# Stick-breaking attention on the Vector engine: masked keep logits formed two heads at a time, with their own buffers and semaphore

A Trainium2 kernel in raw Bass, reviewed for correctness before it was run.

## The reference

~~~python
import math
import jax, jax.numpy as jnp
from jax import lax
import numpy as np
D_MODEL = 1024
BATCH = 1
SEQ = 256
DEPTH = 2
HEAD_DIM = 64
A_HEADS = D_MODEL // (4 * HEAD_DIM)
B_HEADS = D_MODEL // (2 * HEAD_DIM)
C_HEADS = D_MODEL // HEAD_DIM
A_QK = A_HEADS * 2 * HEAD_DIM
A_VW = A_HEADS * 2 * HEAD_DIM
B_W = B_HEADS * HEAD_DIM
C_W = C_HEADS * HEAD_DIM
EVEN_SPLITS = (A_QK, 2 * A_QK, 2 * A_QK + A_VW, 2 * A_QK + A_VW + B_W,
               2 * A_QK + A_VW + 2 * B_W, 2 * A_QK + A_VW + 3 * B_W)
EVEN_IN = 2 * A_QK + A_VW + 3 * B_W + B_HEADS
EVEN_OUT = A_VW + B_W
N_GROUPS = 4
N_EXPERTS = 8
TOP_K = 2
D_EXPERT = D_MODEL // 2
ROPE_THETA = 10000.0
Q_BLOCK = 128
RMS_EPS = 1e-6
FORGET_BIAS = 3.0
MAX_POS_OFFSET = 1024
kernel_name = 'hybrid_diff_fox_stickbreak_hmoe'
def rms_norm(x, g):
    xf = x.astype(jnp.float32)
    y = xf * lax.rsqrt(jnp.mean(xf * xf, axis=-1, keepdims=True) + RMS_EPS)
    return (y * g.astype(jnp.float32)).astype(x.dtype)
def rope(x, positions):
    d = x.shape[-1]
    half = d // 2
    inv = ROPE_THETA ** (-2.0 * jnp.arange(half, dtype=jnp.float32) / d)
    ang = positions.astype(jnp.float32)[..., None] * inv
    cos = jnp.cos(ang)[:, :, None, :]
    sin = jnp.sin(ang)[:, :, None, :]
    xf = x.astype(jnp.float32)
    x1, x2 = xf[..., :half], xf[..., half:]
    return jnp.concatenate([x1 * cos - x2 * sin, x2 * cos + x1 * sin], axis=-1).astype(x.dtype)
def causal_mask(i0, i1, strict):
    t = jnp.arange(i0, i1)[:, None]
    s = jnp.arange(i1)[None, :]
    return (t > s) if strict else (t >= s)
def sweep_query_blocks(block_fn, seq):
    return jnp.concatenate([block_fn(i0, i0 + Q_BLOCK) for i0 in range(0, seq, Q_BLOCK)], axis=1)
def diff_fox_mixer(h, positions, w_in, b_f, qn_a, kn_a, lam, subln_g, qn_b, kn_b, w_out, layer_idx):
    bsz, seq, _ = h.shape
    scale = HEAD_DIM ** -0.5
    proj = h @ w_in
    qa, ka, va, qb, kb, vb, fb = jnp.split(proj, list(EVEN_SPLITS), axis=-1)
    qa = rope(rms_norm(qa.reshape(bsz, seq, 2 * A_HEADS, HEAD_DIM), qn_a), positions)
    ka = rope(rms_norm(ka.reshape(bsz, seq, 2 * A_HEADS, HEAD_DIM), kn_a), positions)
    qa = qa.reshape(bsz, seq, A_HEADS, 2, HEAD_DIM)
    ka = ka.reshape(bsz, seq, A_HEADS, 2, HEAD_DIM)
    va = va.reshape(bsz, seq, A_HEADS, 2 * HEAD_DIM)
    lambda_init = 0.8 - 0.6 * math.exp(-0.3 * layer_idx)
    lam32 = lam.astype(jnp.float32)
    lam_full = (jnp.exp(jnp.sum(lam32[0] * lam32[1])) - jnp.exp(jnp.sum(lam32[2] * lam32[3]))
                + lambda_init)
    def diff_block(i0, i1):
        s = jnp.einsum('bqhcd,bkhcd->bhcqk', qa[:, i0:i1], ka[:, :i1]).astype(jnp.float32) * scale
        p = jax.nn.softmax(jnp.where(causal_mask(i0, i1, False), s, -jnp.inf), axis=-1)
        w = (p[:, :, 0] - lam_full * p[:, :, 1]).astype(va.dtype)
        return jnp.einsum('bhqk,bkhe->bqhe', w, va[:, :i1])
    o_a = sweep_query_blocks(diff_block, seq)
    o_a = rms_norm(o_a, subln_g) * (1.0 - lambda_init)
    qb = rms_norm(qb.reshape(bsz, seq, B_HEADS, HEAD_DIM), qn_b)
    kb = rms_norm(kb.reshape(bsz, seq, B_HEADS, HEAD_DIM), kn_b)
    vb = vb.reshape(bsz, seq, B_HEADS, HEAD_DIM)
    log_f = jax.nn.log_sigmoid((fb + b_f).astype(jnp.float32))
    cum_f = jnp.transpose(jnp.cumsum(log_f, axis=1), (0, 2, 1))
    def fox_block(i0, i1):
        s = (jnp.einsum('bqhd,bkhd->bhqk', qb[:, i0:i1], kb[:, :i1]).astype(jnp.float32) * scale
             + (cum_f[:, :, i0:i1, None] - cum_f[:, :, None, :i1]))
        p = jax.nn.softmax(jnp.where(causal_mask(i0, i1, False), s, -jnp.inf), axis=-1)
        return jnp.einsum('bhqk,bkhd->bqhd', p.astype(vb.dtype), vb[:, :i1])
    o_b = sweep_query_blocks(fox_block, seq)
    o = jnp.concatenate([o_a.reshape(bsz, seq, A_VW), o_b.reshape(bsz, seq, B_W)], axis=-1)
    return o @ w_out
def stick_breaking_mixer(h, w_in, w_out):
    bsz, seq, _ = h.shape
    scale = HEAD_DIM ** -0.5
    q, k, v = jnp.split(h @ w_in, 3, axis=-1)
    q = q.reshape(bsz, seq, C_HEADS, HEAD_DIM)
    k = k.reshape(bsz, seq, C_HEADS, HEAD_DIM)
    v = v.reshape(bsz, seq, C_HEADS, HEAD_DIM)
    def sb_block(i0, i1):
        z = jnp.einsum('bqhd,bkhd->bhqk', q[:, i0:i1], k[:, :i1]).astype(jnp.float32) * scale
        mask = causal_mask(i0, i1, True)
        log_beta = jax.nn.log_sigmoid(z)
        log_keep = jnp.where(mask, jax.nn.log_sigmoid(-z), 0.0)
        later = lax.cumsum(log_keep, axis=3, reverse=True) - log_keep
        a = jnp.where(mask, jnp.exp(log_beta + later), 0.0).astype(v.dtype)
        return jnp.einsum('bhqk,bkhd->bqhd', a, v[:, :i1])
    o = sweep_query_blocks(sb_block, seq)
    return o.reshape(bsz, seq, C_W) @ w_out
def hier_moe(h, w_gr, b_gr, w_er, b_er, w1, w3, w2):
    bsz, seq, d = h.shape
    hf = h.reshape(bsz * seq, d)
    g_prob = jax.nn.softmax((hf @ w_gr + b_gr).astype(jnp.float32), axis=-1)
    g_w, g_idx = lax.top_k(g_prob, 1)
    g_onehot = jax.nn.one_hot(g_idx[:, 0], N_GROUPS, dtype=jnp.float32)
    e_all = (jnp.einsum('nd,gde->nge', hf, w_er) + b_er).astype(jnp.float32)
    e_logits = jnp.einsum('nge,ng->ne', e_all, g_onehot)
    e_w, e_idx = lax.top_k(jax.nn.softmax(e_logits, axis=-1), TOP_K)
    e_w = e_w / jnp.sum(e_w, axis=-1, keepdims=True)
    within = jnp.einsum('nk,nke->ne', e_w, jax.nn.one_hot(e_idx, N_EXPERTS, dtype=jnp.float32))
    gate = ((g_onehot * g_w)[:, :, None] * within[:, None, :]).astype(h.dtype)
    y = jnp.zeros_like(hf)
    for g in range(N_GROUPS):
        hid = (jax.nn.silu(jnp.einsum('nd,edf->nef', hf, w1[g]))
               * jnp.einsum('nd,edf->nef', hf, w3[g]))
        y = y + jnp.einsum('nef,efd->nd', hid * gate[:, g, :, None], w2[g])
    return y.reshape(bsz, seq, d)
def setup_inputs(seed: int = 0) -> dict:
    key = jax.random.key(seed)
    ks = jax.random.split(key, 32)
    f32 = jnp.float32
    def nrm(k, shape, s):
        return jax.random.normal(k, shape, f32) * s
    n_even = (DEPTH + 1) // 2
    n_odd = DEPTH // 2
    D = D_MODEL
    positions = (jnp.arange(SEQ, dtype=jnp.int32)[None, :]
                 + jax.random.randint(ks[2], (BATCH, 1), 0, MAX_POS_OFFSET, dtype=jnp.int32))
    return {
        'x': nrm(ks[0], (BATCH, SEQ, D), 1.0),
        'c': nrm(ks[1], (BATCH, D), 1.0),
        'positions': positions,
        'mod_w': nrm(ks[3], (DEPTH, D, 6 * D), 0.5 * D ** -0.5),
        'mod_b': nrm(ks[4], (DEPTH, 6 * D), 0.02),
        'norm1_g': 1.0 + nrm(ks[5], (DEPTH, D), 0.02),
        'norm2_g': 1.0 + nrm(ks[6], (DEPTH, D), 0.02),
        'ev_w_in': nrm(ks[7], (n_even, D, EVEN_IN), D ** -0.5),
        'ev_b_f': FORGET_BIAS + nrm(ks[8], (n_even, B_HEADS), 0.5),
        'ev_qn_a': 1.0 + nrm(ks[9], (n_even, HEAD_DIM), 0.02),
        'ev_kn_a': 1.0 + nrm(ks[10], (n_even, HEAD_DIM), 0.02),
        'ev_lam': nrm(ks[11], (n_even, 4, HEAD_DIM), 0.1),
        'ev_subln_g': 1.0 + nrm(ks[12], (n_even, 2 * HEAD_DIM), 0.02),
        'ev_qn_b': 1.0 + nrm(ks[13], (n_even, HEAD_DIM), 0.02),
        'ev_kn_b': 1.0 + nrm(ks[14], (n_even, HEAD_DIM), 0.02),
        'ev_w_out': nrm(ks[15], (n_even, EVEN_OUT, D), EVEN_OUT ** -0.5),
        'od_w_in': nrm(ks[16], (n_odd, D, 3 * C_W), D ** -0.5),
        'od_w_out': nrm(ks[17], (n_odd, C_W, D), C_W ** -0.5),
        'moe_w_gr': nrm(ks[18], (DEPTH, D, N_GROUPS), D ** -0.5),
        'moe_b_gr': nrm(ks[19], (DEPTH, N_GROUPS), 0.01),
        'moe_w_er': nrm(ks[20], (DEPTH, N_GROUPS, D, N_EXPERTS), D ** -0.5),
        'moe_b_er': nrm(ks[21], (DEPTH, N_GROUPS, N_EXPERTS), 0.01),
        'moe_w1': nrm(ks[22], (DEPTH, N_GROUPS, N_EXPERTS, D, D_EXPERT), D ** -0.5),
        'moe_w3': nrm(ks[23], (DEPTH, N_GROUPS, N_EXPERTS, D, D_EXPERT), D ** -0.5),
        'moe_w2': nrm(ks[24], (DEPTH, N_GROUPS, N_EXPERTS, D_EXPERT, D), D_EXPERT ** -0.5),
    }
def reference(x, c, positions, mod_w, mod_b, norm1_g, norm2_g, ev_w_in, ev_b_f, ev_qn_a, ev_kn_a,
              ev_lam, ev_subln_g, ev_qn_b, ev_kn_b, ev_w_out, od_w_in, od_w_out, moe_w_gr, moe_b_gr,
              moe_w_er, moe_b_er, moe_w1, moe_w3, moe_w2):
    c_act = jax.nn.silu(c)
    for l in range(DEPTH):
        mod = c_act @ mod_w[l] + mod_b[l]
        shift1, scale1, gate1, shift2, scale2, gate2 = [m[:, None, :] for m in jnp.split(mod, 6, axis=-1)]
        h = rms_norm(x, norm1_g[l]) * (1.0 + scale1) + shift1
        if l % 2 == 0:
            e = l // 2
            mix = diff_fox_mixer(h, positions, ev_w_in[e], ev_b_f[e], ev_qn_a[e], ev_kn_a[e], ev_lam[e],
                                 ev_subln_g[e], ev_qn_b[e], ev_kn_b[e], ev_w_out[e], l)
        else:
            o = l // 2
            mix = stick_breaking_mixer(h, od_w_in[o], od_w_out[o])
        x = x + gate1 * mix
        h = rms_norm(x, norm2_g[l]) * (1.0 + scale2) + shift2
        x = x + gate2 * hier_moe(h, moe_w_gr[l], moe_b_gr[l], moe_w_er[l], moe_b_er[l],
                                 moe_w1[l], moe_w3[l], moe_w2[l])
    return x
_drawn_inputs = setup_inputs
def setup_inputs(seed=0):
    import zlib
    import numpy as np
    out = dict(_drawn_inputs(seed))
    spreads = {}
    factors = {'norm1_g': 6.726,
     'norm2_g': 3.399,
     'ev_qn_a': 8.0,
     'ev_kn_a': 8.0,
     'ev_lam': 2.701,
     'ev_subln_g': 8.0,
     'ev_qn_b': 8.0,
     'ev_kn_b': 8.0,
     'moe_b_gr': 8.0,
     'moe_b_er': 6.251}
    for name, (base, spread) in spreads.items():
        noise = np.random.default_rng([zlib.crc32(name.encode()), seed]).standard_normal(out[name].shape)
        drawn = base * np.exp(spread * noise) if base else spread * noise
        out[name] = __import__('jax').numpy.asarray(drawn.astype(out[name].dtype))
    for name, factor in factors.items():
        out[name] = (out[name] * factor).astype(out[name].dtype)
    return out
~~~

## The kernel before

This version passed the check below.

Parts that the change does not touch are left out, as marked.

~~~python
import math
from contextlib import ExitStack
import numpy as np
import concourse.bass as bass
from concourse import mybir
ALU = mybir.AluOpType
ACT = mybir.ActivationFunctionType
F32 = mybir.dt.float32
I32 = mybir.dt.int32
AX_X = mybir.AxisListType.X
P = 128
D = 1024
T = 256
TT = T // P
KC = D // P
DEPTH = 2
HD = 64
NHH = 16
GROUPS = 4
EXPERTS = 8
NE = GROUPS * EXPERTS
LOGITS = GROUPS + NE
FE = D // 2
FC = FE // P
SEATS = 32
ROUNDS = T // SEATS
QUADS = NE // 4
COL = 512
RING = 6
IN_UNITS = 6
OUT_UNITS = D // COL
FIRST, GATE1, SECOND, GATE2, NEXT, HIGH = range(6)
MOD_ROWS = ((0, 1), (2,), (3, 4), (5,), (0, 1), (0, 1))
MOD_UNITS = (2, 2, 4, 2, 4, 2)
LOW_ITEMS = 4
GATE_THEN_OUT = [(GATE2, 0), (GATE2, 1), ("out", 0), ("out", 1)]
DENSE_ORDER = [[(FIRST, 0), (FIRST, 1), (HIGH, 0), (HIGH, 1), ("in", 0), ("in", 1), (GATE1, 0), (GATE1, 1)] +
# ... lines 38 to 40 left out
DENSE_UNITS = [len(order) for order in DENSE_ORDER]
MOD_AT = [[[order.index((g, e)) for e in range(MOD_UNITS[g]) if (g, e) in order] for g in range(6)]
          for order in DENSE_ORDER]
IN_AT = [[order.index(("in", u)) for u in range(IN_UNITS)] for order in DENSE_ORDER]
OUT_AT = [[order.index(("out", u)) for u in range(OUT_UNITS)] for order in DENSE_ORDER]
BY_DVE = [[kind in ((GATE1, SECOND) if l else (NEXT,)) for kind, _ in DENSE_ORDER[l]] for l in range(DEPTH)]
PE_UNITS = [DENSE_UNITS[l] - sum(BY_DVE[l]) for l in range(DEPTH)]
EARLY_ITEMS = TT * IN_UNITS // 2
LATE_PARTS = [{0: [(6, 1)], 1: [(7, 0), (7, 1)], 2: [(8, 0), (8, 1)], 3: [(9, 0), (9, 1)],
# ... lines 50 to 53 left out
EXPERT_SLOTS = RING + 2
LATE_SUMS_BANK = 5
PAIR_UNITS = 24
LEAD_CHUNKS = 2
LEAD = LEAD_CHUNKS * FE
GATHERS = 2 + 4
LAST_PAIR = QUADS // 2 - 1
ALONE = (6, 7)
SHARED = 5
LAST_UNITS = list(range(12)) + [u for u in range(12) if u not in ALONE]
LAG = (2, 3)
SECOND_AT = 8
GATE_LOADS_AT = 9
COL_LOADS_AT = 13
ROUTER_LOADS_AT = 15
ALONE_AT = (3, 1)
APART_AT = (4, 4)
SECOND_PART_AT = (12, 2)
SECOND_COLS_AT = (13, 4)
GATE2_AT = ((14, 15), (12, 13))
ADD_SUMS_AT = (17, 1)
NEXT_AHEAD = 4
NEXT_SUMS = {0: 5, 1: 1, 2: 1, 3: 1, 4: 1, 5: 1, 6: 1, 7: 1}
PARTS = ({FIRST: 1, GATE1: 3, SECOND: 4, GATE2: 7}, {FIRST: 5, SECOND: 8, GATE2: 10})
HT_STEPS = 6
O_SQUARE_AT = 11
COPY_FIRST_FROM = 10
O_READY_AT = 13
O_TURN_AT = 14
MIXED_AT = (9, 12, 16)
O_OUT_AT = (15, 14)
QUAD_UNITS = 12
EXPERT_UNITS = QUAD_UNITS * QUADS
LAYER_UNITS = PE_UNITS[0] + EXPERT_UNITS
ATT = P + T
SCALE = HD ** -0.5
EPS = 1e-6
FAR = -1e30
ROPE_THETA = 10000.0
TWO_PI_A = 6.28125
TWO_PI_B = 2.0 ** -10 + 2.0 ** -11 + 2.0 ** -12 + 2.0 ** -13 + 2.0 ** -14 + 2.0 ** -15 + 2.0 ** -16
TWO_PI_C = float(2 * math.pi - TWO_PI_A - TWO_PI_B)
ROUNDER = 1.5 * 2.0 ** 23
PI_BELOW = 3.1415925
EXP_AND_LN = "natural_log_exp_and_others"
FIRST_SLOTS = [0, 1, 2, 3, 4, 5, 0, 1, 2, 3, 4, 5, 0, 1, 2, 0, 1, 3, 4, 2, 5, 0, 1, 3]
FREED = [4, 2, 5, 0, 1, 3]
def occupant(u, slot):
    return max(v for v in range(u) if FIRST_SLOTS[v] == slot)
def plan_slots():
# ... lines 104 to 106 left out
    for l in range(DEPTH):
        units = []
        lead = min(l, 1)
        for u in range(DENSE_UNITS[l]):
            slot = FIRST_SLOTS[u] if l == 0 else RING if u < lead else order[(u - lead) % RING]
# ... lines 112 to 121 left out
DENSE_AT, EXPERT_AT = plan_slots()
SPARE = T
# ... lines 124 to 139 left out
PAIR_FILLS = 16 * PAIR_UNITS // EXPERT_SLOTS
# ... lines 141 to 149 left out
def allocate(nc, ctx):
    m = Machine()
    def sb(name, shape, dt=F32):
        return ctx.enter_context(nc.sbuf_tensor(name, shape, dt))
    def sem(name):
        return ctx.enter_context(nc.semaphore(name))
    m.bank = [ctx.enter_context(nc.psum_tensor(f"bank{i}", [P, COL], F32)) for i in range(8)]
# ... lines 157 to 161 left out
    m.work = sb("work", [P, 8 * COL])
    m.att = sb("att", [P, 6 * ATT])
    m.slots = [m.ring[:, i, :] for i in range(RING)] + [m.work[:, :], m.tokens[:, :]]
    m.x = m.tokens[:, 0:TT * D].rearrange("p (t d) -> p t d", t=TT)
# ... lines 166 to 194 left out
    m.part = m.region[:, 7 * D + SPARE - COL:7 * D + SPARE]
    m.raw = [m.work[:, i * COL:(i + 1) * COL] for i in range(2)]
    m.normed = [m.work[:, (2 + i) * COL:(3 + i) * COL] for i in range(2)]
    m.tmp = m.work[:, 6 * COL:7 * COL]
    m.tmp2 = m.work[:, 7 * COL:8 * COL]
    m.first_b = [m.tmp, m.tmp2]
    m.first_g = m.normed[0][0:KC, 0:P]
    spare = [m.att[:, 2 * D + LOGITS * i:2 * D + LOGITS * (i + 1)] for i in range(2)]
    m.shift_sum, m.bias = spare
    m.logits = m.att[:, 2 * D + 2 * LOGITS:2 * D + 4 * LOGITS].rearrange("p (t n) -> p t n", t=TT)
    m.sc, m.pr, m.pT = ([m.att[:, i * ATT:(i + 1) * ATT] for i in pair] for pair in ((0, 1), (2, 3), (4, 5)))
    m.pT4 = m.pT + [m.h[:, 1, T + i * ATT:T + (i + 1) * ATT] for i in range(2)]
    m.mixed = m.h[:, 0, :].rearrange("p (c t) -> p c t", c=4)
    m.c_col = sb("c_col", [P, KC])
# ... lines 209 to 216 left out
    m.eps = sb("eps", [P, 1])
    m.causal = sb("causal", [P, ATT])
    m.carry = m.causal
    m.strict = sb("strict", [P, ATT])
    m.iota = sb("iota", [P, T])
    m.iota_i = m.raw[0][:, 0:T].bitcast(I32)
    m.head_row = m.h[:, 0, :].rearrange("p (h q) -> p h q", h=8)
    m.pos_i = sb("pos_i", [P, TT], I32)
    m.pos = sb("pos", [P, TT])
    m.inv = sb("inv", [P, HD // 2])
    m.ang = m.normed[0][:, 0:4 * TT * HD // 2].rearrange("p (i t e) -> p i t e", i=4, t=TT)
    m.sub_g = sb("sub_g", [P, 1])
    m.lam_in = m.region[:, 0:4 * HD].rearrange("p (i e) -> p i e", i=4)
    m.lam_t = m.region[:, 4 * HD:6 * HD].rearrange("p (i e) -> p i e", i=2)
    m.lam_s = sb("lam_s", [P, 4])
    m.f_b = sb("f_b", [P, 8])
    m.f_t = sb("f_t", [P, 3, TT, 8])
    m.log_f = sb("log_f", [P, TT, 8])
    m.cum_q = sb("cum_q", [P, TT, 8])
    m.cum_k = m.h[:, 1, 0:T]
    m.log_f2 = m.h[:, 1, T:2 * T].rearrange("p (t h) -> p t h", t=TT)
    m.f_part = m.h[:, 1, 2 * T:3 * T]
    m.sq_sum = sb("sq_sum", [P, 8])
    m.rstd = sb("rstd", [P, 8])
    m.low = sb("low", [P, NHH, TT])
    m.row_sum = sb("row_sum", [P, NHH, TT])
    m.row_inv = sb("row_inv", [P, NHH, TT])
    m.r_w = sb("r_w", [P, DEPTH, KC, LOGITS])
    m.r_b = sb("r_b", [1, DEPTH, LOGITS])
    m.g_pick = sb("g_pick", [P, 3, TT, GROUPS])
    m.e_pick = sb("e_pick", [P, 4, TT, NE])
    m.r_arg = sb("r_arg", [P, TT, GROUPS + 1])
    m.rs = sb("rs", [P, 9, TT])
    m.gate = sb("gate", [P, TT, NE])
    m.sent = sb("sent", [P, TT, NE])
    m.weight = sb("weight", [P, NE])
    m.rank = sb("rank", [P, TT, NE + 4])
    m.most = sb("most", [P, 1])
    m.rounds_f = sb("rounds_f", [P, ROUNDS])
    m.over = sb("over", [P, ROUNDS])
    m.over_i = sb("over_i", [P, ROUNDS], I32)
    m.ring_full = [sem(f"ring_full{i}") for i in range(EXPERT_SLOTS)]
    m.alone_full = sem("alone_full")
    m.low_full = [sem(f"low_full{i}") for i in range(2)]
    m.last_full = sem("last_full")
    m.apart_full = sem("apart_full")
    m.lead_full = sem("lead_full")
    m.ring_used = sem("ring_used")
    m.mod_used = sem("mod_used")
    m.got = {n: sem(f"got_{n}") for n in ("x", "c", "small", "mod_cols", "late_cols", "gate_b", "router")}
    m.stored = sem("stored")
    m.dve_step = sem("dve_step")
    m.act_step = sem("act_step")
    m.pool_step = sem("pool_step")
    names = """low_part low_made low_ready first_b_clear consts eps_ready gate_b_clear f_clear f_pick_ready forget_pe forget_dve rows_ready c_act_done c_ready part_ready gates_summed cols_summed sums_added cols_made cols_ready row_made row_ready
        rstd_done h0_ready h1_ready hT_turned hT_dve hT_act
        proj_done proj_copied var8_ready rstd8_done qk_normed qk_turned qk_copied f_ln f_ready cum_copied
        ang_ready trig_done lam_ready lam_exp
        scored sc_moved sc_ready prob_done w_ready p_turned pT_copied pv_done o_squared o_ready oT_turned oT_copied
        out_done out_moved x_added carry_ready sb_soft sb_arg sb_exp
        router_scaled bias_made bias_ready logits_moved
        x_placed routed r_arg_ready r_exp h_chunked sent_ready ranked over_ready y_ready y1_ready more_loaded"""
    m.s = {n: sem(n) for n in names.split()}
    m.moe = {}
    for l in range(DEPTH):
        for path in ("first", "more"):
            if l and path == "first":
                m.moe[l, path] = m.moe[0, path]
                continue
            m.moe[l, path] = {n: sem(f"{n}_{path}{l}") for n in (
                "sel_made", "gate_made", "gathered", "seated_dve", "seated_act", "silu_done", "hid_ready", "turned", "turned_copied",
                "y_half", "y_copied")}
        for i in range(RING):
            m.moe[l, "more"][f"full{i}"] = sem(f"more_full{i}_{l}")
        m.moe[l, "more"]["used"] = sem(f"more_used_{l}")
        m.moe[l, "end"] = sem(f"moe_end_{l}")
    return m
def wait_used(eng, m, l, path, n, units):
    if path == "first":
        eng.wait_ge(m.ring_used, l * (LAYER_UNITS - EXPERT_UNITS) + PE_UNITS[l] + units + QUAD_UNITS * n)
    else:
        eng.wait_ge(m.moe[l, path]["used"], units + QUAD_UNITS * n)
def expert_unit(m, a, l, quad, u, halves=False):
    which, rest = divmod(u, 4)
    w = a[("moe_w1", "moe_w3", "moe_w2")[which]][l]
    v = w.rearrange("g (s j) (p k) f -> (g s) p j (k f)", s=2, p=P)[bass.ds(quad, 1)]
    if which < 2 or not halves:
        v = v[:, :, rest:rest + 1, :]
    else:
        v = v[:, :, :, rest * D:(rest + 1) * D]
    return v.rearrange("a p j n -> (a p) j n")
def unit_tile(slot, u, halves=False):
    return slot.rearrange("p (j n) -> p j n", j=4 if u >= 8 and halves else 1)
def slot_tall(m, slot):
    return m.slots[slot].rearrange("p (k n) -> p k n", k=4)
def slot_rows(m, slot):
    return m.slots[slot].rearrange("p (k n) -> p k n", k=2)
def slot_pairs(m, slot):
    return m.slots[slot].rearrange("p (k g n) -> p k g n", k=4, g=2)
def slot_wide(m, slot):
    return m.slots[slot].rearrange("p (k n) -> p k n", k=KC)
def program_sync(sp, m, a, out):
    sp.dma_start(m.c_col[:, :], a["c"].rearrange("b (p k) -> (b p) k", k=KC)).then_inc(m.got["c"], 16)
    def dense_source(l, u):
        kind, n = DENSE_ORDER[l][u]
        if kind == "out":
            w = (a["ev_w_out"] if l == 0 else a["od_w_out"])[0]
            return w.rearrange("(k p) n -> p k n", p=P)[:, 4 * n:4 * n + 4, :]
        if kind != "in":
            rows, lo = KC // MOD_UNITS[kind], MOD_ROWS[kind][0] * D
# ... lines 327 to 356 left out
    for l in range(DEPTH):
# ... lines 358 to 394 left out
        for i in range(PAIR_UNITS):
            if i < RING:
                wait_dense(sp, m, l, DENSE_UNITS[l] - RING + i if l else occupant(DENSE_UNITS[0], FREED[i]))
            elif i == RING:
                sp.wait_ge(m.s["x_added"], TT * (2 * l + 1))
            elif i == RING + 1:
                sp.wait_ge(m.s["h_chunked"], TT * (l + 1))
# ... lines 402 to 442 left out
IN_ORDER = [[0, 1, 2, 3, 4, 5], [0, 2, 4, 1, 3, 5]]
def program_pool(pool, m):
# ... lines 445 to 456 left out
    pool.memset(m.pick[:, :, :], 0.0).then_inc(step, 1)
    for tile, value in ((m.upper, 1.0), (m.above, 1.0), (m.causal, 0.0), (m.strict, 0.0)):
        pool.memset(tile[:, :], value).then_inc(step, 1)
    pool.memset(m.f_wide[:, :, :], 0.0).then_inc(m.s["f_clear"], 1)
# ... lines 461 to 468 left out
    for lo in (0, 2 * P):
        mask(m.causal[:, lo:lo + P], [[-1, P]], 1, ALU.is_ge, -FAR).then_inc(done, 1)
        mask(m.strict[:, lo:lo + P], [[-1, P]], 1, ALU.is_gt, FAR).then_inc(done, 1)
    pool.tensor_copy(m.iota[:, :], m.iota_i[:, :]).then_inc(done, 1)
    pool.tensor_copy(m.rounds_f[:, :], m.over_i[:, :]).then_inc(done, 1)
# ... lines 474 to 488 left out
    for b in range(2):
        mask(m.head_row, [[-1, 8], [0, P]], 1, ALU.not_equal, 1.0, base=-64 * b).then_inc(
            step if b == 0 else m.s["rows_ready"], 1)
        pool.wait_ge(step, 17)
    pool.wait_ge(m.s["sc_moved"], NHH)
    pool.memset(m.carry[:, :], 1.0).then_inc(step, 1)
    pool.wait_ge(step, 18)
    for lo, base in ((0, -1), (P, P - 1), (2 * P, -1)):
        mask(m.carry[:, lo:lo + P], [[-1, P]], 1, ALU.is_gt, 0.0, base=base).then_inc(m.s["carry_ready"], 1)
ONES_AND_IDENT = 2
CONSTS = ONES_AND_IDENT + HD // 2 + 2 + 4 + 2 + 4 + 2
# ... lines 500 to 546 left out
LATE_COLS = ((0, SECOND), (1, FIRST), (1, SECOND))
GATE_B_LOADS = 4
FIRST_LOADS = 5
SMALL_LOADS = 9
ROUTER_LOADS = DEPTH * (GROUPS + 3)
def program_tensor(pe, m):
# ... lines 553 to 587 left out
    def add_sums(l):
        pe.wait_ge(s["cols_summed"], l + 1)
        if l == 0:
            pe.wait_ge(s["sc_moved"], NHH)
        out = bank[0 if l == 0 else LATE_SUMS_BANK]
        for j in range(4):
# ... lines 594 to 675 left out
    def turn_qk(j):
# ... lines 677 to 681 left out
        for c in range(4):
            last = pe.transpose(bank[turn_bank(j)][:, c * P:(c + 1) * P], m.normed[j % 2][:, c * P:(c + 1) * P],
                                m.ident[:, :])
        last.then_inc(s["qk_turned"], 1)
# ... lines 686 to 709 left out
    def scores(l, hh):
# ... lines 711 to 723 left out
        if hh >= 2:
            pe.wait_ge(s["sc_moved"] if l == 0 else s["sb_arg"], hh)
        last = {}
        for t, lo, n in ((0, 0, P), (1, P, T)):
# ... lines 728 to 735 left out
        for half in range(2):
            last[half].then_inc(s["scored"], 1)
    def turn_weights(l, w, src, n):
        if w >= 1:
# ... lines 740 to 773 left out
    def turn_half(half):
        for t in range(TT):
            pe.wait_ge(s["o_ready"], TT * half + t + 1)
            o = m.normed[t][:, :] if half == 0 else m.h[:, t, half * COL:(half + 1) * COL]
            for c in range(4):
                last = pe.transpose(bank[o_bank(half, t)][:, c * P:(c + 1) * P], o[:, c * P:(c + 1) * P],
                                    m.ident[:, :])
            last.then_inc(s["oT_turned"], 1)
    def project_out(l, half, i):
# ... lines 783 to 788 left out
        if half == 0 and i >= 2:
            pe.wait_ge(s["out_moved"], 8 * l + i - 1)
        if half == 1 and i < 2:
            pe.wait_ge(s["out_moved"], 8 * l + 3 + i)
        w = slot_tall(m, slot)
        for k in range(4):
# ... lines 795 to 797 left out
            last = pe.matmul(bank[out_bank(half, i)][:, :], chunk[:, t * P:(t + 1) * P],
                             w[:, k, u * COL:(u + 1) * COL], start=(k == 0), stop=(k == 3))
        last.then_inc(s["out_done"] if i < 3 else m.ring_used, 1)
    def attend(l):
        for step in range(NHH + LAG[l] + 1):
            if l == 0 and step == 0:
                project_item(0, EARLY_ITEMS, (0,))
            if step < NHH and step % 2 == 0:
                scores(l, step)
            hh = step - LAG[l]
            w = weights_of(l, hh)
            if w is not None:
                n = 12 * l + w
                if l == 1:
                    pe.wait_ge(s["sb_exp"], w + 1)
                elif w < 4:
                    pe.wait_ge(s["w_ready"], 2 * (w + 1))
# ... lines 815 to 856 left out
    def turn_rows(l):
        pe.wait_ge(s["bias_ready"], l + 1)
        pe.wait_ge(s["part_ready"], PARTS[l][GATE2])
        for t in range(TT):
            pe.wait_ge(s["x_added"], TT * 2 * l + t + 1)
            for k in range(KC):
                last = pe.transpose(row_turned_at(bank, k, t), m.x[:, t, k:D:KC], m.ident[:, :])
# ... lines 864 to 1050 left out
def weights_of(l, hh):
    if not 0 <= hh < NHH:
        return None
    if l == 1:
# ... lines 1055 to 1075 left out
def program_scalar(act, m, a):
# ... lines 1077 to 1083 left out
    def norm_rows(l):
        act.wait_ge(s["x_added"], TT * 2 * l + 1)
        chain.link(fn(m.h[:, 0, :], m.x[:, 0, :], ACT.Square, accum_out=m.sq_sum[:, 0:1]))
        chain.link(inverse_root(m.sq_sum[:, 0:1], m.rstd[:, 0:1], D))
        copy_rows_turned(l, 0, 0)
        act.wait_ge(s["x_added"], TT * 2 * l + 2)
        chain.link(fn(m.h[:, 1, :], m.x[:, 1, :], ACT.Square, accum_out=m.sq_sum[:, 1:2]))
        copy_rows_turned(l, 1, 1)
# ... lines 1092 to 1096 left out
    def norm(n):
        for t in range(TT):
            if n:
                act.wait_ge(s["x_added"], TT * (n - 1) + t + 1)
            else:
                act.wait_ge(m.got["x"], 16)
# ... lines 1103 to 1129 left out
    def copy_item(l, i):
# ... lines 1131 to 1135 left out
        elif l == 0:
            j = 4 * group + i % EARLY_ITEMS
            if j >= 2:
                act.wait_ge(s["qk_normed"], j - 1)
            act.copy(m.raw[j % 2][:, :], b[:, :]).then_inc(s["proj_copied"], 1)
        else:
            out = m.qk[:, 2 * group + u % 3, 2 * half:2 * half + 2, :]
# ... lines 1143 to 1184 left out
    def copy_weights(l, step):
# ... lines 1186 to 1194 left out
        pT = m.pT4[w % 4] if l else m.pT[w % 2]
        act.copy(pT[:, :], bank[2][:, 0:ATT]).then_inc(s["pT_copied"], 1)
    def square_heads():
        act.wait_ge(s["pv_done"], 4)
        for t in range(TT):
            fn(m.normed[t][:, :], bank[o_bank(0, t)][:, :], ACT.Square).then_inc(s["o_squared"], 1)
    def attend_even():
        for step in range(NHH + LAG[0]):
            late_item(0, step)
            if step >= COPY_FIRST_FROM:
                copy_weights(0, step)
            if step < NHH:
                act.wait_ge(s["sc_ready"], 2 * step + 1)
                if step >= 2:
                    if step <= 9 and step % 2:
                        act.wait_ge(s["w_ready"], 2 * (step // 2))
                    elif step <= 9:
                        act.wait_ge(s["p_turned"], min(step // 2, 4))
                    else:
                        act.wait_ge(s["p_turned"], step - 5)
                for t, lo, n in ((0, 0, P), (1, P, T)):
                    if t:
                        act.wait_ge(s["sc_ready"], 2 * step + 2)
                    fn(m.pr[step % 2][:, lo:lo + n], m.sc[step % 2][:, lo:lo + n], ACT.Exp, scale=-1.0,
                       bias=m.low[:, step, t:t + 1], accum_out=m.row_sum[:, step, t:t + 1]).then_inc(
                        s["prob_done"], 1)
# ... lines 1221 to 1228 left out
    def attend_odd():
        for step in range(NHH + LAG[1]):
            late_item(1, step)
            if step < NHH:
                b = step % 2
                act.wait_ge(s["scored"], NHH + step + 1)
                if step >= 2:
                    act.wait_ge(s["sb_arg"], step - 1)
                chain.link(fn(m.sc[b][:, :], bank[b][:, 0:ATT], ACT.Abs, scale=SCALE))
                chain.link(fn(m.sc[b][:, :], m.sc[b][:, :], ACT.Exp, scale=-1.0))
                fn(m.sc[b][:, :], m.sc[b][:, :], ACT.Ln, bias=1.0).then_inc(s["sb_soft"], 1)
            hh = step - 1
            if 0 <= hh < NHH:
                act.wait_ge(s["sb_arg"], hh + 1)
                if hh >= 2:
                    act.wait_ge(s["p_turned"], 12 + hh - 1)
                fn(m.pr[hh % 2][:, :], m.normed[hh % 2][:, 0:ATT], ACT.Exp).then_inc(s["sb_exp"], 1)
            copy_weights(1, step)
            if step in MIXED_AT:
# ... lines 1248 to 1318 left out
def program_vector(dve, m):
    s, bank = m.s, m.bank
    chain = Chain(dve, m.dve_step)
    link = chain.link
    tt, ts, stt = dve.tensor_tensor, dve.tensor_scalar, dve.scalar_tensor_tensor
    def angles():
        link(dve.tensor_copy(m.pos[:, :], m.pos_i[:, :]))
# ... lines 1326 to 1329 left out
        for part in (TWO_PI_A, TWO_PI_B, TWO_PI_C):
            link(stt(ang, turns, -part, ang, ALU.mult, ALU.add))
        link(ts(t, ang, -1.0, None, ALU.mult))
        link(tt(t, t, ang, ALU.max))
        ts(r, t, -1.0, math.pi / 2, ALU.mult, ALU.add).then_inc(s["ang_ready"], 1)
        ts(ang, ang, PI_BELOW, -PI_BELOW, ALU.min, ALU.max).then_inc(s["ang_ready"], 1)
    def lambdas():
        link(tt(m.lam_t[:, :, :], m.lam_in[:, 0:4:2, :], m.lam_in[:, 1:4:2, :], ALU.mult))
        dve.tensor_reduce(m.lam_s[:, 0:2], m.lam_t[:, :, :], AX_X, ALU.add).then_inc(s["lam_ready"], 1)
        dve.wait_ge(s["lam_exp"], 1)
        init = 0.8 - 0.6 * math.exp(-0.3 * 0)
        link(stt(m.lam_s[:, 0:1], m.lam_s[:, 3:4], -init, m.lam_s[:, 2:3], ALU.add, ALU.subtract))
    def mod_part(l, group):
        if l == 1 and group in (FIRST, SECOND):
# ... lines 1344 to 1364 left out
    def sum_mods(l, group, e):
# ... lines 1366 to 1368 left out
        for i in range(4):
# ... lines 1370 to 1376 left out
            else:
                ins = stt(total, w, c, total, ALU.mult, ALU.add)
            if i < 3:
                link(ins)
# ... lines 1381 to 1385 left out
    def sum_next(j, n):
        for j in range(j, j + n):
# ... lines 1388 to 1396 left out
            else:
                ins = stt(total, w, c, total, ALU.mult, ALU.add)
            if i < 3:
                link(ins)
# ... lines 1401 to 1410 left out
    def mod_cols(l, group):
# ... lines 1412 to 1415 left out
        out, out_shift = modulation(m, 2 * l + (group == SECOND))
        link(stt(out[:, :], made[:, :, 1], 1.0, m.mod_b[:, l, scale, :], ALU.add, ALU.add))
        link(tt(out[:, :], out[:, :], m.norm_g[:, int(group == SECOND), l, :], ALU.mult))
        tt(out_shift[:, :], made[:, :, 0], m.mod_b[:, l, shift, :], ALU.add).then_inc(s["cols_ready"], 1)
# ... lines 1420 to 1427 left out
    def first_half(half):
# ... lines 1429 to 1437 left out
        ks = slice(4 * half, 4 * half + 4)
        link(stt(m.scale[:, ks], made[:, :, 1], 1.0, m.norm_g[:, 0, 0, ks], ALU.add, ALU.mult))
        ready = s["cols_ready" if half else "low_ready"]
        dve.tensor_copy(m.shift[:, ks], made[:, :, 0]).then_inc(ready, 1)
# ... lines 1442 to 1454 left out
    def forget():
# ... lines 1456 to 1460 left out
        dve.wait_ge(s["f_ln"], 1)
        link(stt(m.log_f[:, :, :], z, 0.0, e, ALU.min, ALU.subtract))
        dve.wait_ge(s["rows_ready"], 1)
        for lo in (0, 64):
# ... lines 1465 to 1469 left out
    def norm_qk(i):
        raw, t, which = m.raw[i % 2], i % TT, i // TT
        tmp, out = m.tmp, m.normed[i % 2]
        dve.wait_ge(s["proj_copied"], (i if i < 4 else i + EARLY_ITEMS - 4) + 1)
        link(tt(tmp[:, :], raw[:, :], raw[:, :], ALU.mult))
        dve.tensor_reduce(m.sq_sum[:, :], heads(tmp[:, :], 8), AX_X, ALU.add).then_inc(s["var8_ready"], 1)
        dve.wait_ge(s["rstd8_done"], i + 1)
        link(tt(heads(tmp[:, :], 8), heads(raw[:, :], 8), wide(m.rstd[:, :], HD), ALU.mult))
        if i >= 2:
            dve.wait_ge(s["qk_turned"], i - 1)
        g = each(m.head_g[:, which, :], 8)
        if which >= 2:
            tt(heads(out[:, :], 8), heads(tmp[:, :], 8), g, ALU.mult).then_inc(s["qk_normed"], 1)
            dve.wait_ge(s["qk_normed"], i + 1)
            return
        link(tt(heads(raw[:, :], 8), heads(tmp[:, :], 8), g, ALU.mult))
        if i == 0:
            dve.wait_ge(s["trig_done"], 2)
        x1, x2 = (heads(raw[:, :], 8)[:, :, lo:lo + 32] for lo in (0, 32))
        a, b = (heads(tmp[:, :], 8)[:, :, lo:lo + 32] for lo in (0, 32))
        c, d = (heads(m.tmp2[:, :], 8)[:, :, lo:lo + 32] for lo in (0, 32))
        y1, y2 = (heads(out[:, :], 8)[:, :, lo:lo + 32] for lo in (0, 32))
        cos, sin = each(m.cos[:, t, :], 8), each(m.sin[:, t, :], 8)
# ... lines 1493 to 1500 left out
    def soften(hh):
        sc, b = m.sc[hh % 2], bank[hh % 2]
        dve.wait_ge(s["scored"], hh + 1)
        if hh >= 2:
            dve.wait_ge(s["prob_done"], 2 * (hh - 1))
        if hh < 8:
            tt(sc[:, :], b[:, 0:ATT], m.causal[:, :], ALU.add).then_inc(s["sc_moved"], 1)
        else:
            stt(sc[:, 0:P], b[:, 0:P], m.cum_q[:, 0, hh - 8:hh - 7], m.causal[:, 0:P], ALU.add, ALU.add).then_inc(
                chain.sem, 1)
            chain.n += 1
            stt(sc[:, P:ATT], b[:, P:ATT], m.cum_q[:, 1, hh - 8:hh - 7], m.causal[:, P:ATT], ALU.add,
                ALU.add).then_inc(s["sc_moved"], 1)
            dve.wait_ge(chain.sem, chain.n)
        dve.wait_ge(s["sc_moved"], hh + 1)
        dve.tensor_reduce(m.low[:, hh, 0:1], sc[:, 0:P], AX_X, ALU.min).then_inc(s["sc_ready"], 1)
        dve.tensor_reduce(m.low[:, hh, 1:2], sc[:, P:ATT], AX_X, ALU.min).then_inc(s["sc_ready"], 1)
    def subtract_parts(w):
        hh = 2 * w + 1
# ... lines 1520 to 1522 left out
        for t, lo, n in ((0, 0, P), (1, P, T)):
            p0, p1 = m.pr[0][:, lo:lo + n], m.pr[1][:, lo:lo + n]
            link(ts(p1, p1, m.row_inv[:, hh, t:t + 1], None, ALU.mult))
            stt(p0, p0, m.row_inv[:, hh - 1, t:t + 1], p1, ALU.mult, ALU.add).then_inc(s["w_ready"], 1)
    def attend_even():
        summed = NEXT_AHEAD
        for step in range(NHH):
            soften(step)
            if step == SECOND_PART_AT[0]:
# ... lines 1532 to 1535 left out
                subtract_parts(step // 2 - 1)
            if 1 <= step <= 4:
                norm_qk(step + 3)
            if step == O_SQUARE_AT + 1:
                sum_squares()
            if step == O_READY_AT:
                norm_heads()
            sum_next(summed, NEXT_SUMS.get(step, 0))
            summed += NEXT_SUMS.get(step, 0)
        dve.sem_inc(s["cols_summed"], 1)
        for i in range(2):
            add_out(0, 0, i)
        mod_part(1, FIRST)
        add_out(0, 0, 2)
        dve.wait_ge(s["prob_done"], 2 * NHH)
        link(dve.reciprocal(m.row_inv[:, 8:16, :], m.row_sum[:, 8:16, :]))
        dve.wait_ge(s["pv_done"], 12)
        for t in range(TT):
            tt(heads(m.h[:, t, COL:D], 8), heads(bank[o_bank(1, t)][:, :], 8), wide(m.row_inv[:, 8:16, t], HD),
               ALU.mult).then_inc(s["o_ready"], 1)
        add_out(0, 0, 3)
        scale_router(0)
        mod_cols(1, FIRST)
        copy_bias(0)
        mod_part(0, GATE2)
    def scale_router(l):
        dve.wait_ge(m.got["router"], 16 * ROUTER_LOADS)
        w = m.r_w[:, l, :, :]
        shifted = m.tmp2[:, 0:KC * LOGITS].rearrange("p (k n) -> p k n", k=KC)
        link(tt(shifted, w, wide(m.shift[:, :], LOGITS), ALU.mult))
        link(dve.tensor_reduce(m.shift_sum, shifted.rearrange("p k n -> p n k"), AX_X, ALU.add))
        tt(w, w, wide(m.scale[:, :], LOGITS), ALU.mult).then_inc(s["router_scaled"], 1)
    def copy_bias(l):
        dve.wait_ge(s["bias_made"], l + 1)
        dve.tensor_copy(m.bias, bank[2][:, COL - LOGITS:COL]).then_inc(s["bias_ready"], 1)
    def sum_squares():
        for t in range(TT):
            dve.wait_ge(s["o_squared"], t + 1)
            ins = dve.tensor_reduce(m.sq_sum[:, 4 * t:4 * t + 4], heads(m.normed[t][:, :], 4), AX_X, ALU.add)
            if t == 0:
                link(ins)
            else:
                ins.then_inc(s["var8_ready"], 1)
    def norm_heads():
        dve.wait_ge(s["rstd8_done"], 9)
        for t in range(TT):
            tt(heads(m.normed[t][:, :], 4), heads(bank[o_bank(0, t)][:, :], 4),
               wide(m.rstd[:, 4 * t:4 * t + 4], 2 * HD), ALU.mult).then_inc(s["o_ready"], 1)
    def break_stick(hh):
        b = hh % 2
        z, sp, arg, keep, kept = bank[b][:, 0:ATT], m.sc[b][:, :], m.normed[b][:, 0:ATT], m.tmp, m.tmp2
        keep, kept = keep[:, 0:ATT], kept[:, 0:ATT]
        dve.wait_ge(s["sb_soft"], hh + 1)
        link(stt(keep, z, -SCALE, m.strict[:, :], ALU.mult, ALU.min))
        link(tt(keep, keep, sp, ALU.subtract))
        link(dve.tensor_tensor_scan(backwards(kept), backwards(m.carry[:, :]), backwards(keep), 0.0,
                                    ALU.mult, ALU.add))
        if hh >= 2:
            dve.wait_ge(s["sb_exp"], hh - 1)
        stt(arg, z, SCALE, kept, ALU.mult, ALU.add).then_inc(s["sb_arg"], 1)
        dve.wait_ge(s["sb_arg"], hh + 1)
    def attend_odd():
        dve.wait_ge(s["carry_ready"], 3)
        for step in range(NHH):
            break_stick(step)
            if step == SECOND_PART_AT[1]:
                mod_part(1, SECOND)
            if step == SECOND_COLS_AT[1]:
                mod_cols(1, SECOND)
        add_first_half(1)
        add_out(1, 0, 3)
        mod_part(1, GATE2)
        scale_router(1)
        copy_bias(1)
    def wait_out(l, half, i):
        if i < 3:
            dve.wait_ge(s["out_done"], 6 * l + 3 * half + i + 1)
        else:
            wait_dense(dve, m, l, OUT_AT[l][half])
    def add_out(l, half, i):
        t, u = divmod(i, OUT_UNITS)
        cols = slice(u * COL, (u + 1) * COL)
        wait_out(l, half, i)
        dve.wait_ge(s["row_ready"], 4 * l + 2)
        tt(m.tmp[:, :], bank[out_bank(half, i)][:, :], m.gate1[:, cols], ALU.mult).then_inc(s["out_moved"], 1)
        dve.wait_ge(s["out_moved"], 8 * l + 4 * half + i + 1)
        ins = tt(m.x[:, t, cols], m.x[:, t, cols], m.tmp[:, :], ALU.add)
        if half == 1 and u == OUT_UNITS - 1:
            ins.then_inc(s["x_added"], 1)
        else:
            link(ins)
    def add_first_half(l):
        for i in range(3):
            add_out(l, 0, i)
    def add_attention(l):
        for t in range(TT):
            for u in range(OUT_UNITS):
                add_out(l, 1, OUT_UNITS * t + u)
            dve.wait_ge(s["x_added"], TT * 2 * l + t + 1)
        for t in range(TT):
            dve.wait_ge(s["hT_turned"], TT * (2 * l + 1) + t + 1)
            half = 1 - t
            dve.tensor_copy(rows_turned(m, t, half),
                            bank[2 * (1 - t) + half][:, :].rearrange("p (k t) -> p k t", k=4)).then_inc(s["hT_dve"], 1)
    def first_of(x, best, n, out, tmp):
        link(tt(tmp, x, wide(best, n), ALU.is_equal))
        link(tt(tmp, tmp, m.weight[:, 0:n].unsqueeze(1).to_broadcast([P, TT, n]), ALU.mult))
        link(dve.tensor_reduce(m.rs[:, 7, :], tmp, AX_X, ALU.max))
        link(tt(out, tmp, wide(m.rs[:, 7, :], n), ALU.is_equal))
    def by_group(ap):
        return ap.rearrange("p t (g e) -> p t g e", g=GROUPS)
    def route(l):
# ... lines 1648 to 1651 left out
        for t in range(TT):
            stt(logits[:, t, :], bank[2][:, LOGITS * t:LOGITS * (t + 1)], m.rstd[:, t:t + 1], m.bias, ALU.mult,
                ALU.add).then_inc(s["logits_moved"], 1)
        dve.wait_ge(s["logits_moved"], TT * (l + 1))
        gl, el = logits[:, :, 0:GROUPS], logits[:, :, GROUPS:LOGITS]
        rs, shift, gap = m.rs, m.r_arg[:, :, 0:GROUPS], m.r_arg[:, :, GROUPS]
        g_hot, g_tmp, bar = (m.g_pick[:, i] for i in range(3))
        e_log, hot1, hot2, tmp = (m.e_pick[:, i] for i in range(4))
        link(dve.tensor_reduce(rs[:, 0, :], gl, AX_X, ALU.max))
        tt(shift, gl, wide(rs[:, 0, :], GROUPS), ALU.subtract).then_inc(s["r_arg_ready"], 1)
# ... lines 1662 to 1664 left out
        link(dve.tensor_reduce(rs[:, 2, :], e_log, AX_X, ALU.max))
        first_of(e_log, rs[:, 2, :], NE, hot1, tmp)
        link(stt(e_log, hot1, FAR, e_log, ALU.mult, ALU.add))
        link(dve.tensor_reduce(rs[:, 3, :], e_log, AX_X, ALU.max))
        first_of(e_log, rs[:, 3, :], NE, hot2, tmp)
        tt(m.sent[:, :, :], hot1, hot2, ALU.add).then_inc(s["sent_ready"], 1)
        tt(gap, rs[:, 3, :], rs[:, 2, :], ALU.subtract).then_inc(s["r_arg_ready"], 1)
        dve.wait_ge(s["sent_ready"], l + 1)
        dve.wait_ge(s["ranked"], 2 * l + 1)
        counts = bank[1][:, 0:TT * NE].rearrange("p (t n) -> p t n", t=TT)
        link(stt(m.rank[:, :, 0:NE], counts, 1.0, m.sent[:, :, :], ALU.add, ALU.mult))
        seat_tokens(m.moe[l, "first"], slice(0, 4), m.iota[:, 0:SEATS])
        dve.wait_ge(s["r_exp"], l + 1)
# ... lines 1678 to 1682 left out
        link(tt(rs[:, 6, :], gap, rs[:, 5, :], ALU.mult))
        link(tt(tmp, hot1, wide(rs[:, 5, :], NE), ALU.mult))
        link(tt(m.gate[:, :, :], hot2, wide(rs[:, 6, :], NE), ALU.mult))
        link(tt(m.gate[:, :, :], m.gate[:, :, :], tmp, ALU.add))
        dve.wait_ge(s["ranked"], 2 * l + 2)
        link(dve.tensor_reduce(m.most[:, :], bank[0][:, 3 * P:3 * P + NE], AX_X, ALU.max))
# ... lines 1689 to 1722 left out
    def experts(l):
# ... lines 1724 to 1738 left out
        for half in range(OUT_UNITS):
            dve.wait_ge(m.moe[l, "end"], half + 1)
            for t in range(TT if l + 1 < DEPTH else 1):
# ... lines 1742 to 1744 left out
                elif half == OUT_UNITS - 1:
                    ins.then_inc(s["x_added"], 1)
                else:
                    link(ins)
    dve.wait_ge(s["c_act_done"], 1)
    dve.tensor_copy(m.c_wide[:, :, :], wide(m.c_act[:, :], 32)).then_inc(s["c_ready"], 1)
    for l in range(DEPTH):
# ... lines 1752 to 1761 left out
        if l == 0:
            dve.wait_ge(m.got["small"], 16 * SMALL_LOADS)
            angles()
            lambdas()
            keep = 1.0 - (0.8 - 0.6 * math.exp(-0.3 * 0))
            link(ts(m.sub_g[:, :], m.sub_g[:, :], keep, None, ALU.mult))
            link(ts(m.head_g[:, 0:3:2, :], m.head_g[:, 0:3:2, :], -SCALE, None, ALU.mult))
            copy_forget()
            norm_qk(0)
# ... lines 1771 to 1806 left out
_INS = ['x', 'c', 'positions', 'mod_w', 'mod_b', 'norm1_g', 'norm2_g', 'ev_w_in', 'ev_b_f', 'ev_qn_a', 'ev_kn_a',
        'ev_lam', 'ev_subln_g', 'ev_qn_b', 'ev_kn_b', 'ev_w_out', 'od_w_in', 'od_w_out', 'moe_w_gr', 'moe_b_gr',
        'moe_w_er', 'moe_b_er', 'moe_w1', 'moe_w3', 'moe_w2']
_OUTS = [((1, T, D), 'float32')]
def kernel(**inputs):
# ... lines 1812 to 1817 left out
    for name in _INS:
        arr = _np.ascontiguousarray(inputs[name])
        arrays[f"in_{name}_dram"] = arr
        args[name] = nc.dram_tensor(f"in_{name}_dram", arr.shape, _mybir.dt.from_np(arr.dtype),
                                    kind="ExternalInput").ap()
    shape, dtype = _OUTS[0]
    out = nc.dram_tensor("out_0_dram", shape, _mybir.dt.from_np(_np.dtype(dtype)), kind="ExternalOutput").ap()
# ... lines 1825 to 1828 left out
~~~

## The change

In layer 1, `break_stick` waited for the Scalar engine's softplus before it did anything, although the scaled and masked logits need only the scores. The change forms those logits for both heads of a pair as soon as the Tensor engine has delivered the pair, so this work overlaps the Abs, Exp and Ln chain. The results go to `m.raw[0]` and `m.raw[1]`, which are idle in layer 1, and a new semaphore `kept_low` orders their use. The arithmetic is unchanged.

~~~diff
--- before.py
+++ after.py
@@ -272,9 +272,9 @@
         rstd_done h0_ready h1_ready hT_turned hT_dve hT_act
         proj_done proj_copied var8_ready rstd8_done qk_normed qk_turned qk_copied f_ln f_ready cum_copied
         ang_ready trig_done lam_ready lam_exp
         scored sc_moved sc_ready prob_done w_ready p_turned pT_copied pv_done o_squared o_ready oT_turned oT_copied
-        out_done out_moved x_added carry_ready sb_soft sb_arg sb_exp
+        out_done out_moved x_added carry_ready kept_low sb_soft sb_arg sb_exp
         router_scaled bias_made bias_ready logits_moved
         x_placed routed r_arg_ready r_exp h_chunked sent_ready ranked over_ready y_ready y1_ready more_loaded"""
     m.s = {n: sem(n) for n in names.split()}
     m.moe = {}
@@ -1582,12 +1582,17 @@
             tt(heads(m.normed[t][:, :], 4), heads(bank[o_bank(0, t)][:, :], 4),
                wide(m.rstd[:, 4 * t:4 * t + 4], 2 * HD), ALU.mult).then_inc(s["o_ready"], 1)
     def break_stick(hh):
         b = hh % 2
-        z, sp, arg, keep, kept = bank[b][:, 0:ATT], m.sc[b][:, :], m.normed[b][:, 0:ATT], m.tmp, m.tmp2
-        keep, kept = keep[:, 0:ATT], kept[:, 0:ATT]
+        z, sp, arg, kept = bank[b][:, 0:ATT], m.sc[b][:, :], m.normed[b][:, 0:ATT], m.tmp2[:, 0:ATT]
+        keep = m.raw[b][:, 0:ATT]
+        if b == 0:
+            dve.wait_ge(s["scored"], NHH + hh + 2)
+            for i in range(2):
+                stt(m.raw[i][:, 0:ATT], bank[i][:, 0:ATT], -SCALE, m.strict[:, :], ALU.mult, ALU.min).then_inc(
+                    s["kept_low"], 1)
+        dve.wait_ge(s["kept_low"], hh + 1)
         dve.wait_ge(s["sb_soft"], hh + 1)
-        link(stt(keep, z, -SCALE, m.strict[:, :], ALU.mult, ALU.min))
         link(tt(keep, keep, sp, ALU.subtract))
         link(dve.tensor_tensor_scan(backwards(kept), backwards(m.carry[:, :]), backwards(keep), 0.0,
                                     ALU.mult, ALU.add))
         if hh >= 2:
~~~

## The check

The check is the build for the chip, then a run in the instruction-level simulator with its race detector on. The run must end, and the outputs must be finite and agree with the reference within bounds. The ways it can end:

A. it passes
B. a data race: two accesses to the same memory (SBUF, PSUM or DRAM) that nothing orders, a PSUM bank conflict among them
C. a semaphore race: a wait that different increments can meet, or an increment or clear that is not ordered with a wait and can change what the wait sees
D. deadlock or hang: instructions wait on each other for ever, whether the build finds the cycle, the simulator stops, or the run times out
E. NaN or inf turns up in an output or on the way
F. wrong values: finite, but they differ from the reference by more than the check allows
G. a read of memory that was never written or still holds another tile's data, or an access out of bounds
H. the build refuses the kernel: no space, an operand or instruction that the hardware rules do not allow, or a check of the builder such as low-precision accumulation
I. the chip stops the program with an error

## The review, before the run

**Riskiest: banks 0 and 1, read by two engines.**
- Before, the first Vector read of `bank[b]` came after `dve.wait_ge(s["sb_soft"], hh + 1)`. `sb_soft` is raised by the Ln that follows the Scalar engine's Abs of the same bank, so the two engines never read it together.
- Now the Vector engine waits only for `s["scored"] >= NHH + hh + 2`, then reads `bank[0]` and `bank[1]`. The Scalar engine waits for `scored >= NHH + step + 1` and, from step 2, `sb_arg >= step - 1`. It then runs `fn(m.sc[b][:, :], bank[b][:, 0:ATT], ACT.Abs, scale=SCALE)`.

Pair 0:
- `scored` reaches 17 and 18 at the end of `scores(1, 0)`. Scalar starts Abs on bank 0 at 17, and Vector starts its `stt` on bank 0 at 18.
- Both cover all 128 partitions and 384 columns, so they overlap at once.
- No semaphore orders them in either direction, because `sb_soft` is now awaited after the read.

Pair hh = 2:
- Scalar needs `sb_arg >= 1` and `scored >= 19`. Vector needs its own head 1 finished and `scored >= 20`. The same overlap recurs.
- Bank 1 is unordered too. Scalar's step 3 needs `sb_arg >= 2`, which already holds before Vector's early read of bank 1, and nothing waits on `kept_low` outside Vector.

The Trainium skill's PSUM page says two different engines on one bank and quadrant collide even when both only read. The visible code keeps to that elsewhere. In `add_attention` Vector copies banks 3 and 0, apparently leaving the other halves to Scalar. `norm_heads` waits for `rstd8_done` after Scalar's Square. The old `sb_soft` wait gave the same protection here.

**Checked and found safe**
- Tensor writes to banks 0 and 1: `scores` for hh >= 2 waits `sb_arg >= hh`, which follows both early reads and both final reads of the previous pair.
- `scored` count: both heads of a pair are scored in one call at even steps, each half incrementing once. The wait for hh + 2 is met by that call, and its gate `sb_arg >= hh` is already met when Vector arrives. There is no cycle.
- `kept_low`: two increments per pair, 16 in all, in Vector order, with one layer using it. The waits at hh + 1 are exact for even and odd heads.
- `keep` rewritten in place: `link` orders the subtraction and the scan. The next pair overwrites `raw` only after both linked scans.
- `kept` in `m.tmp2`: the read that makes `arg` is awaited through `sb_arg` before the next scan.
- `m.raw` is `work[:, 0:2 * COL]`, 384 of 512 columns per head, disjoint from `normed`, `tmp` and `tmp2`. `work` is also slot 6. Layer 1's unit 0 sits there, but `normed` and `tmp` in the same slot were already reused at this stage. The expert load into it waits for `x_added`.
- `raw[1]` now lives across the calls between heads, such as `mod_part(1, SECOND)` after step 2 and `mod_cols` after step 4. Their visible lines do not touch `raw`; the omitted lines leave a small doubt.
- Each `stt` has one PSUM input and one SBUF input, all starting at partition 0.
- Semaphores number about 153, under the 256 on the core, of which some are reserved.
- Numerics: same operations, same order per head, same fp32.

**Least trusted place:** the two early `stt` reads of `bank[i]`, which nothing orders against the Abs. The remaining doubt is whether the race detector reports a collision of two reads.

Chances: A 32%, B 60%, C 1%, D 1%, E 1%, F 3%, G 1%, H 1%, I 0%.

Forecast: B

## The result

The version failed with a data race.

~~~text
PsumBankConflict: PSUM bank conflict (core 0): DVE READ(bank0) and the earlier Activation READ(bank0) both use PSUM bank 0, partitions 0-31, and nothing orders them: the earlier instruction is Activation instruction #196 and engine DVE is only synchronized with Activation instructions through #192. Two engines may not access one 2048-byte PSUM bank within the same 32-partition quadrant at the same time, reads included and whether or not their bytes overlap (here partitions 0-127 on Activation and 0-127 on DVE): the bank is one single-ported RAM per partition and the hardware does not arbitrate. On trn2 the NEFF runs to completion and NRT reports TRAINIUM_NC_ERROR_TYPE_PSUM_COLLISION (NRT_EXEC_COMPLETED_WITH_ERR, code 1004), a colliding read can return corrupted data and a colliding Activation or DVE write is mostly dropped; measured for every pairing of a PE write, an Activation read or write and a DVE read or write in one block, clean across quadrants and across banks. Order the two with a semaphore wait, or put them on different banks. (neuron-cc's scheduler fences such pairs, in a pass concourse does not run; Tile serializes the accesses to each PSUM bank.)
Prior Instruction I-4269 : ACT Activation wait:S[scored]>=17 out=[dt.float32@att_set:[[2304, 128], [1, 384]]] in=[dt.float32@bank0_set:[[512, 128], [1, 384]], 0, 0.125, 0] func=ActivationFunctionType.Abs  update:S[act_step]++1
Current Instruction I-5458 : DVE TensorScalarPtr wait:S[scored]>=18 out=[dt.float32@work_set:[[4096, 128], [1, 384]]] in=[dt.float32@bank0_set:[[512, 128], [1, 384]], -0.125, dt.float32@strict_set:[[384, 128], [1, 384]]] op0=AluOpType.mult reverse0=False op1=AluOpType.min reverse1=False apply_transpose=False is_tensor_scalar_addr=False is_scalar_tensor_tensor=True is_tensor_tensor_scan=False negate_second_output=False  update:S[kept_low]++1
~~~

## The repair

A later version passed the same check. Against the failing version:

~~~diff
--- before.py
+++ after.py
@@ -267,19 +267,19 @@
     m.stored = sem("stored")
     m.dve_step = sem("dve_step")
     m.act_step = sem("act_step")
     m.pool_step = sem("pool_step")
     names = """low_part low_made low_ready first_b_clear consts eps_ready gate_b_clear f_clear f_pick_ready forget_pe forget_dve rows_ready c_act_done c_ready part_ready gates_summed cols_summed sums_added cols_made cols_ready row_made row_ready
         rstd_done h0_ready h1_ready hT_turned hT_dve hT_act
         proj_done proj_copied var8_ready rstd8_done qk_normed qk_turned qk_copied f_ln f_ready cum_copied
         ang_ready trig_done lam_ready lam_exp
         scored sc_moved sc_ready prob_done w_ready p_turned pT_copied pv_done o_squared o_ready oT_turned oT_copied
-        out_done out_moved x_added carry_ready kept_low sb_soft sb_arg sb_exp
+        out_done out_moved x_added carry_ready sb_abs sb_soft sb_arg sb_exp
         router_scaled bias_made bias_ready logits_moved
         x_placed routed r_arg_ready r_exp h_chunked sent_ready ranked over_ready y_ready y1_ready more_loaded"""
     m.s = {n: sem(n) for n in names.split()}
     m.moe = {}
     for l in range(DEPTH):
         for path in ("first", "more"):
             if l and path == "first":
                 m.moe[l, path] = m.moe[0, path]
                 continue
@@ -1228,19 +1228,24 @@
                 copy_turned_half(0)
     def attend_odd():
         for step in range(NHH + LAG[1]):
             late_item(1, step)
             if step < NHH:
                 b = step % 2
                 act.wait_ge(s["scored"], NHH + step + 1)
                 if step >= 2:
                     act.wait_ge(s["sb_arg"], step - 1)
-                chain.link(fn(m.sc[b][:, :], bank[b][:, 0:ATT], ACT.Abs, scale=SCALE))
+                size = fn(m.sc[b][:, :], bank[b][:, 0:ATT], ACT.Abs, scale=SCALE)
+                if b == 0:
+                    size.then_inc(s["sb_abs"], 1)
+                    act.wait_ge(s["sb_abs"], step // 2 + 1)
+                else:
+                    chain.link(size)
                 chain.link(fn(m.sc[b][:, :], m.sc[b][:, :], ACT.Exp, scale=-1.0))
                 fn(m.sc[b][:, :], m.sc[b][:, :], ACT.Ln, bias=1.0).then_inc(s["sb_soft"], 1)
             hh = step - 1
             if 0 <= hh < NHH:
                 act.wait_ge(s["sb_arg"], hh + 1)
                 if hh >= 2:
                     act.wait_ge(s["p_turned"], 12 + hh - 1)
                 fn(m.pr[hh % 2][:, :], m.normed[hh % 2][:, 0:ATT], ACT.Exp).then_inc(s["sb_exp"], 1)
             copy_weights(1, step)
@@ -1577,27 +1582,26 @@
             else:
                 ins.then_inc(s["var8_ready"], 1)
     def norm_heads():
         dve.wait_ge(s["rstd8_done"], 9)
         for t in range(TT):
             tt(heads(m.normed[t][:, :], 4), heads(bank[o_bank(0, t)][:, :], 4),
                wide(m.rstd[:, 4 * t:4 * t + 4], 2 * HD), ALU.mult).then_inc(s["o_ready"], 1)
     def break_stick(hh):
         b = hh % 2
-        z, sp, arg, kept = bank[b][:, 0:ATT], m.sc[b][:, :], m.normed[b][:, 0:ATT], m.tmp2[:, 0:ATT]
-        keep = m.raw[b][:, 0:ATT]
+        z, sp, arg, keep, kept = bank[b][:, 0:ATT], m.sc[b][:, :], m.normed[b][:, 0:ATT], m.tmp, m.tmp2
+        keep, kept = keep[:, 0:ATT], kept[:, 0:ATT]
         if b == 0:
-            dve.wait_ge(s["scored"], NHH + hh + 2)
-            for i in range(2):
-                stt(m.raw[i][:, 0:ATT], bank[i][:, 0:ATT], -SCALE, m.strict[:, :], ALU.mult, ALU.min).then_inc(
-                    s["kept_low"], 1)
-        dve.wait_ge(s["kept_low"], hh + 1)
+            dve.wait_ge(s["sb_abs"], hh // 2 + 1)
+            link(stt(keep, z, -SCALE, m.strict[:, :], ALU.mult, ALU.min))
         dve.wait_ge(s["sb_soft"], hh + 1)
+        if b:
+            link(stt(keep, z, -SCALE, m.strict[:, :], ALU.mult, ALU.min))
         link(tt(keep, keep, sp, ALU.subtract))
         link(dve.tensor_tensor_scan(backwards(kept), backwards(m.carry[:, :]), backwards(keep), 0.0,
                                     ALU.mult, ALU.add))
         if hh >= 2:
             dve.wait_ge(s["sb_exp"], hh - 1)
         stt(arg, z, SCALE, kept, ALU.mult, ALU.add).then_inc(s["sb_arg"], 1)
         dve.wait_ge(s["sb_arg"], hh + 1)
     def attend_odd():
         dve.wait_ge(s["carry_ready"], 3)
~~~

## Which parts matter

Each of these was run through the same check:

- the repair without its part at lines 1237 to 1237 (from `chain.link(fn(m.sc[b][:, :], bank[b][:, 0:ATT], ACT.Abs, scale=SCALE))`) of the failing version: deadlocked ("DeadlockException: Deadlock detected! / simulate(): machine quiescent with 25 timeline(s) still parked — deadlock: /   core 0 I-2638: parked on DeviceAcquire { device: Engine { engine: PE, component: WAIT_STAGE }, role: OTHER, parts: DeviceParts { mask: 65535, mode: 0 } }")

## Why

**The fault.** The change moved Vector's first read of banks 0 and 1 from after the Scalar engine's softplus to just after the scores arrive:

- Vector: `dve.wait_ge(s["scored"], NHH + hh + 2)`, then two `stt` reading `bank[i][:, 0:ATT]`.
- Scalar: `act.wait_ge(s["scored"], NHH + step + 1)`, then `fn(m.sc[b][:, :], bank[b][:, 0:ATT], ACT.Abs, scale=SCALE)`.

Both waits are on the Tensor engine's count. They order each reader after the writer and say nothing about the two readers.

The waits printed in the message give the trip. `scored>=17` is 16 + 0 + 1, so the Abs belongs to step 0. `scored>=18` is 16 + 0 + 2, so the `stt` belongs to head 0, and its input is bank 0, so `i` is 0. The tool finds Vector synchronized with Scalar only through #192, while the Abs is #196. No increment made at or after that Abs had been awaited by Vector. Both cover partitions 0-127, so they share every quadrant, and two reads are enough for the conflict.

Before the change, `dve.wait_ge(s["sb_soft"], hh + 1)` came first. The Ln that raises `sb_soft` follows the Abs in Scalar's chain, so that wait carried the order. The change left the wait in place, but after the early bank reads.

Bank 1 stands the same way by reading. Nothing orders its early `stt` against Scalar's odd-step Abs. The run stopped at bank 0, so this was not shown.

**The repair.**
- On even steps the Abs itself raises `sb_abs`, and Vector waits `dve.wait_ge(s["sb_abs"], hh // 2 + 1)` before its `stt`. There are eight increments, against waits for 1 to 8 on each engine.
- On odd heads the `stt` goes back behind `sb_soft`, and the early read of bank 1 is gone.
- The other direction is held by Scalar's existing `act.wait_ge(s["sb_arg"], step - 1)`. From step 2 on, Scalar's Abs returns to a bank only after Vector's last read of it for head `step - 2`.

This is a real order between the engines, so it cures the fault. Even heads can still overlap their `stt` with Exp and Ln.

Scalar's own `act.wait_ge(s["sb_abs"], step // 2 + 1)` stands in for the `chain.link` between Abs and the in-place Exp. The return of `keep` from `m.raw` to `m.tmp` has nothing to do with the bank conflict. It follows from no longer holding two heads' values at once. Replacing `kept_low` in the name list is bookkeeping.

**The run without the Scalar part.** With the old Abs line, no printed line raises `sb_abs`. In Vector's order, the wait in `break_stick(0)` comes before the `stt` and before head 0's `sb_arg` increment. In Scalar's order, steps 0 and 1 do their Abs, Exp and Ln, and then `act.wait_ge(s["sb_arg"], hh + 1)` with hh = 0 needs that increment. In the Tensor engine's order, `scores(1, 2)` follows `scores(1, 0)` and needs `sb_arg` at 2. So Vector waits for a count that never comes, and the others wait behind Vector. The message itself names only a parked PE wait stage out of 25 timelines.

That run shows that the increment is needed once Vector waits on it. It does not show the race returning.

**Not settled.** No run removed Vector's `sb_abs` wait alone, or restored the early odd read alone. Keeping both early reads in `m.raw`, each behind its own head's Abs, was not run.

## On a chip

Yes, if the two reads meet in time: the Trainium skill's PSUM page reports that ScalarE and VectorE reads of one bank and quadrant raise `PSUM_COLLISION`, end with status 1004 and mostly return wrong data to the colliding readers. The code puts nothing between them; whether they would overlap on a given run is not shown.

## The review in hindsight

The review was right, down to the pair of instructions. The deciding step was to ask what `sb_soft` had ordered besides `sp`: "No semaphore orders them in either direction, because `sb_soft` is now awaited after the read." It put 17 and 18 against each other for pair 0, and those are the waits the tool printed.

The doubt it named as remaining, whether two reads would be reported, is closed by the message: "reads included".

One phrase went further than the code: "so they overlap at once". The code shows only that nothing orders the two reads. When Vector arrives also depends on its earlier work and on `carry_ready`, and the tool's finding needs no overlap in time.

## What to carry to other kernels

When an access to PSUM is moved ahead of a wait, list everything that wait ordered, including another engine's read of the same bank. Two engines that both wait on the producer's semaphore are ordered by those waits after the producer but not against each other, and on PSUM two engines' reads of one bank and quadrant already conflict. Put the increment on the other engine's last access to the bank and wait on it before the moved access, and check the other direction too: what makes the other engine's next access to that bank wait for the moved one. Add the increment and the wait together: here the wait without its increment deadlocked.
